# A change to a kernel

A Trainium2 kernel in raw Bass. Each change is traced through the code before it is run; then its result is given, and at the end why.

## The inputs

From the reference program:

~~~python
D_MODEL = 1024
BATCH = 1
SEQ = 512
DEPTH = 1
CONV_WIDTH = D_MODEL
CONV_TAPS = 3
POOL_WIDTH = D_MODEL
POOL_WINDOWS = (2, 4, 8, 16)
N_POOL_GROUPS = len(POOL_WINDOWS)
POOL_GROUP = POOL_WIDTH // N_POOL_GROUPS
N_BRANCHES = 2
IN_COLS = 3 * CONV_WIDTH + POOL_WIDTH + N_BRANCHES * D_MODEL
PEER_HEADS = 8
N_KEYS = 128
N_EXPERTS = N_KEYS * N_KEYS
PEER_TOPK = 16
QUERY_DIM = 256
HALF_QUERY = QUERY_DIM // 2
TOKEN_CHUNK = 128
EPS = 1e-6
kernel_name = "hybrid_shortconv_pool_peer_block"
_drawn_inputs = setup_inputs
def setup_inputs(seed: int = 0) -> dict:
    key = jax.random.key(seed)
    ks = jax.random.split(key, 18)
    f32 = jnp.float32
    L, D = DEPTH, D_MODEL
    nrm = lambda k, shape, sc: (jax.random.normal(k, shape, f32) * sc)
    return {
        "x": jax.random.normal(ks[0], (BATCH, SEQ, D), f32),
        "norm_mix_g": 1.0 + nrm(ks[1], (L, D), 0.02),
        "w_in": nrm(ks[2], (L, D, IN_COLS), D ** -0.5),
        "conv_w": nrm(ks[3], (L, CONV_TAPS, CONV_WIDTH), CONV_TAPS ** -0.5),
        "w_conv_out": nrm(ks[4], (L, CONV_WIDTH, D), CONV_WIDTH ** -0.5),
        "pool_w": nrm(ks[5], (L, N_POOL_GROUPS, POOL_GROUP, POOL_GROUP), POOL_GROUP ** -0.5),
        "pool_scale": 1.0 + nrm(ks[6], (L, POOL_WIDTH), 0.02),
        "w_pool_out": nrm(ks[7], (L, POOL_WIDTH, D), POOL_WIDTH ** -0.5),
        "w_out": nrm(ks[8], (L, D, D), D ** -0.5),
        "norm_ffn_g": 1.0 + nrm(ks[9], (L, D), 0.02),
        "w_query": nrm(ks[10], (L, D, PEER_HEADS * QUERY_DIM), D ** -0.5),
        "sub_keys": nrm(ks[11], (L, PEER_HEADS, 2, N_KEYS, HALF_QUERY), HALF_QUERY ** -0.5),
        "expert_u": nrm(ks[12], (L, N_EXPERTS, D), D ** -0.5),
        "expert_v": nrm(ks[13], (L, N_EXPERTS, D), 0.5),
        "norm_final_g": 1.0 + nrm(ks[14], (D,), 0.02),
    }
def setup_inputs(seed=0):
    import zlib
    import numpy as np
    out = dict(_drawn_inputs(seed))
    spreads = {}
    factors = {}
    for name, (base, spread) in spreads.items():
        noise = np.random.default_rng([zlib.crc32(name.encode()), seed]).standard_normal(out[name].shape)
        drawn = base * np.exp(spread * noise) if base else spread * noise
        out[name] = __import__('jax').numpy.asarray(drawn.astype(out[name].dtype))
    for name, factor in factors.items():
        out[name] = (out[name] * factor).astype(out[name].dtype)
    return out
~~~

## The kernel

This version passes the check below. Parts that the changes do not touch are left out, as marked.

~~~python
from contextlib import ExitStack
import numpy as np
import concourse.bass as bass
import concourse.mybir as mybir
F32, F32R, U32 = mybir.dt.float32, mybir.dt.float32r, mybir.dt.uint32
BF16 = mybir.dt.bfloat16
F16 = mybir.dt.float16
ALU, ACT, AX = mybir.AluOpType, mybir.ActivationFunctionType, mybir.AxisListType
P = 128
T = 512
D = 1024
NB = D // P
# ... lines 13 to 16 left out
TOPK = 16
KEYS = 128
HALVES = 2 * HEADS
CHUNKS = T // P
# ... lines 21 to 25 left out
SLOTS = 4
# ... lines 27 to 32 left out
AT_QUERY = AT_OUT + NB
AT_U = AT_QUERY + HALVES
AT_V = AT_U + KEYS
N_TILES = AT_V + KEYS
GT = P
DT = T - GT
PAIRS = HEADS * TOPK
EXTRA = 24
SHARED = 8
EXTRA_GROUPS = EXTRA // SHARED
EXTRA_LOAD = 4
EXTRA_BANK = (6, 4, 6)
SPREAD = P // SHARED
DU = DT - EXTRA
# ... lines 47 to 52 stand in the diff
PAIRS_OF_HEADS = HEADS // 2
TOPK_STEPS = CHUNKS * PAIRS_OF_HEADS - 4
ONEHOT_AT = TOPK_STEPS + 3
ROUND = 2
TOKENS_PER_ROUND = 64
# ... lines 58 to 63 stand in the diff
MASKS_PER_ROUND = TOKENS_PER_ROUND // MASKED
# ... lines 65 to 77 stand in the diff
EXTRA_SPAN = DT - MASKED * EXTRA_MASK
assert EXTRA_END <= EXTRA_FIRST + 3 * sum(DOTS_ROUND) and EXTRA_MASK > MASKS_PER_ROUND * (ROUNDS - 1)
KEPT_STEPS = 6
assert U_STEPS - KEPT_STEPS >= PLAIN_AT - ROUND and KEPT_STEPS == 6
KEPT_J = DT // P
DOTS_LEFT = U_ROWS - ROWS_V
# ... lines 84 to 92 left out
USES_QUERY = USES_OUT + NB // SLOTS
USES_U = USES_QUERY + HALVES // SLOTS
# ... lines 95 to 98 left out
V_BANK = (6, 4, 0, 2)
# ... lines 100 to 107 left out
def g_pieces(block, m):
    first = G_FIRST[min(block, 2) - 1]
    tiles = E2_BLOCK - first
    done = lambda n: -(-N_PIECES * n // tiles) if n > 0 else 0
    return range(done(m - first), done(m - first + 1))
def u_row(q):
# ... lines 114 to 119 stand in the diff
    def __init__(self, nc, at):
        self.nc, self.at = nc, at
    def __call__(self, name, shape, dtype=F32):
        size = (2 if dtype in (BF16, F16) else 4) * int(np.prod(shape[1:]))
        tensor = self.nc.alloc_sbuf_tensor_at(name, shape, dtype, offset=self.at)
        self.at += -(-size // ALIGN) * ALIGN
        return tensor
class Chain:
    def __init__(self, engine, sem):
        self.engine, self.sem, self.count, self.base = engine, sem, 0, 0
# ... lines 130 to 132 left out
    def leave(self, passes):
        assert self.count == self.per_pass, (self.count, self.per_pass)
        self.base, self.count = self.start + passes * self.per_pass, 0
    def did(self, instruction):
        instruction.then_inc(self.sem, 1)
        self.count += 1
    def wait(self):
        self.engine.wait_ge(self.sem, self.base + self.count)
    def hold(self, carrier):
# ... lines 142 to 148 stand in the diff
        h_at = fixed.at
        h_t = fixed("h_t", [P, NB, T])
        w_raw = fixed("w_raw", [P, SLOTS, D])
        w_hi = fixed("w_hi", [P, SLOTS, D], F32R)
        w_lo = fixed("w_lo", [P, SLOTS, D], F32R)
        xn_at = fixed.at
        xn_hi = fixed("xn_hi", [P, NB, T], F32R)
        xn_lo = fixed("xn_lo", [P, NB, T], F32R)
        scratch_at = fixed.at
        scratch = fixed("scratch", [P, 2, T])
        row_stat_at = fixed.at
        row_stat = fixed("row_stat", [P, T])
        stat = fixed("stat", [P, 5, CHUNKS])
        warm = fixed("warm", [P, 3])
        row_sum = fixed("row_sum", [P, CHUNKS, 2])
        row_norm = fixed("row_norm", [P, 5, CHUNKS])
        ones = fixed("ones", [P, P])
# ... lines 166 to 177 left out
        in_loop = MemoryMap(nc, front.at)
        c_sb = in_loop("c_sb", [P, T])
        z_pad = in_loop("z_pad", [P, TAPS - 1 + T])
        conv = in_loop("conv", [P, 2, T])
        u_f = in_loop("u_f", [P, T])
        p_pad = in_loop("p_pad", [P, PAD + T])
        sums = in_loop("sums", [P, 2, PAD + T])
# ... lines 185 to 190 stand in the diff
        sig_a = gate_loop("sig_a", [P, T])
        sig_b = gate_loop("sig_b", [P, T])
        peer = MemoryMap(nc, fixed.at)
# ... lines 194 to 196 left out
        rest = MemoryMap(nc, peer.at)
# ... lines 198 to 220 left out
        parts = rest("parts", [P, 4, 4, TOPK], U32)
# ... lines 222 to 274 left out
        squares = MemoryMap(nc, xn_at)("squares", [P, NB, T])
        out_sb = MemoryMap(nc, h_at)("out_sb", [P, CHUNKS, D])
# ... lines 277 to 282 stand in the diff
        raw_loaded = [sem(f"raw_loaded{k}") for k in range(SLOTS)]
        half_loaded, half_hi, half_lo = sem("half_loaded"), sem("half_hi"), sem("half_lo")
        hi_done = sem("hi_done")
        lo_done = sem("lo_done")
        job_done = sem("job_done")
        bank_free = [sem(f"bank_free{b}") for b in range(SLOTS)]
        consts = sem("consts")
        squared = sem("squared")
# ... lines 291 to 325 left out
        rows_loaded = [sem(f"rows_loaded{k}") for k in range(ROW_SLOTS)]
# ... lines 327 to 346 left out
        def _(sp):
            def load_raw(source, k, n, slot):
                if not isinstance(n, int) or n >= SLOTS:
                    sp.wait_ge(lo_done, n - SLOTS + 1)
                sp.dma_start(w_raw[:, slot, :], source[ds(k), :, :].rearrange("o p d -> (o p) d")
                             ).then_inc(raw_loaded[slot], 16)
# ... lines 353 to 367 left out
            for k in range(HALVES):
                if k == 2 * SLOTS:
                    sp.wait_ge(job_done, AT_QUERY)
# ... lines 371 to 385 left out
            def load_v_group(g):
                e2 = SLOTS * (g - KEPT_STEPS) % KEYS
                for b in range(SLOTS):
# ... lines 389 to 395 left out
                    if block < U_STEPS // BLOCK:
                        if block == 1 and m == G_FIRST[0]:
                            sp.wait_ge(job_done, AT_V)
# ... lines 399 to 403 left out
            for g in range(U_STEPS):
                if g == BLOCK:
                    sp.wait_ge(job_done, AT_V)
# ... lines 407 to 416 left out
        def _(pool):
# ... lines 418 to 423 left out
            pool.iota(iota_key[:], pattern=[[1, KEYS], [0, 2]], base=0, channel_multiplier=0,
                      allow_small_or_imprecise_dtypes=True).then_inc(consts, 1)
# ... lines 426 to 431 stand in the diff
                                        in_offset=bass.IndirectOffsetOnAxis(ap=index, axis=0)
                                        ).then_inc(rows_loaded[slot], 16)
# ... lines 434 to 440 stand in the diff
                if q == EXTRA_SHOWN + ROW_SLOTS:
                    pool.wait_ge(index_stored, 16)
                    for h in range(EXTRA_GROUPS):
                        pool.dma_start(expert_extra[:, h * SHARED:(h + 1) * SHARED],
                                       index_dram[h * SHARED:(h + 1) * SHARED, :].rearrange(
                                           "t (q j) -> (t q) j", j=SHARED)).then_inc(index_loaded, 16)
                if q == EXTRA_FIRST:
                    pool.wait_ge(index_loaded, 16 * EXTRA_GROUPS)
                if q >= ROW_SLOTS:
                    pool.wait_ge(rows_used, q - ROW_SLOTS + 1)
                pool.sem_inc(wait_carried, 1)
                kind, r = u_row(q)
                gather(u_rows, (expert_extra if kind else expert)[:, r:r + 1], q % ROW_SLOTS)
            for r in range(PAIRS):
                if r < ROW_SLOTS:
                    pool.wait_ge(rows_used, U_ROWS - ROW_SLOTS + r + 1)
                else:
                    pool.wait_ge(v_rows_used, r - ROW_SLOTS + 1)
                pool.sem_inc(wait_carried, 1)
                gather(v_d, expert[:, r:r + 1], r % ROW_SLOTS)
        @block.scalar
        def _(act):
# ... lines 463 to 467 left out
            def split_weight(n, slot, times):
                act.wait_ge(raw_loaded[slot], 16 * times)
                if not isinstance(n, int) or n >= SLOTS:
                    act.wait_ge(job_done, n - SLOTS + 1)
                act.activation(w_hi[:, slot, :], w_raw[:, slot, :], ACT.Copy).then_inc(hi_done, 1)
# ... lines 473 to 475 left out
            def square_x(j):
                act.activation(squares[:, j, :], h_t[:, j, :], ACT.Square).then_inc(squared, 1)
# ... lines 478 to 480 left out
            for j in range(NB):
                if j % (NB // X_PARTS) == 0:
                    act.wait_ge(x_loaded[j * X_PARTS // NB], 16)
                act.activation(xg_hi[j], h_t[:, j, :], ACT.Copy,
                               scale=params[:, COL_G_MIX + j:COL_G_MIX + j + 1]).then_inc(xg_h, 1)
# ... lines 486 to 498 stand in the diff
            split_weight(3, 3, 1)
            act.wait_ge(spread, 1)
            act.activation(row_stat[:], bank[5][:], ACT.Copy).then_inc(spread_copied, 1)
            def norm_block(j):
                act.wait_ge(xn_f, j + 1)
                act.activation(xn_hi[:, j, :], scratch[:, j % 2, :], ACT.Copy).then_inc(xn_h, 1)
            def pool_hi(i):
                act.wait_ge(pf_ready, i + 1)
                act.activation(mix_hi[:, ds(i), :].rearrange("p o t -> p (o t)"), pool_f[:], ACT.Copy
                               ).then_inc(ph_ready, 1)
            def u_high(i):
                act.wait_ge(uf_ready, i + 1)
                act.activation(u_hi[:, ds(i), :].rearrange("p o t -> p (o t)"), u_f[:], ACT.Copy).then_inc(uh_ready, 1)
# ... lines 512 to 522 left out
            with act.Fori(RAW_GROUPS, NB) as i:
                act.wait_ge(job_done, SLOTS * i + 1)
                act.activation(p_pad[:, PAD:], bank[0][:], ACT.Copy).then_inc(p_copied, 1)
                split_weight(SLOTS * i + 4, 0, i + 2)
                act.wait_ge(job_done, SLOTS * i + 2)
                act.activation(c_sb[:], bank[1][:], ACT.Copy).then_inc(c_copied, 1)
                split_weight(SLOTS * i + 5, 1, i + 2)
                pool_hi(i)
                split_weight(SLOTS * i + 6, 2, i + 2)
                split_weight(SLOTS * i + 7, 3, i + 2)
                u_high(i)
            for g in range(N_POOL):
                act.wait_ge(job_done, AT_POOL + g + 1)
                for jo in range(2):
                    j = 2 * g + jo
# ... lines 538 to 543 stand in the diff
                    act.activation(sig[:], bank[b][:], ACT.Sigmoid).then_inc(sigmoids, 1)
                    split_weight(SLOTS * i + (AT_GATE + SLOTS + b), b, i + (NB + 3))
                for b in (2, 3):
                    split_weight(SLOTS * i + (AT_GATE + SLOTS + b), b, i + (NB + 3))
                act.wait_ge(gf_ready, i + 1)
                act.activation(merged_hi[:, ds(i), :], scratch[:, 0, :], ACT.Copy).then_inc(gh_ready, 1)
            load_root_table(2)
            with act.Fori(0, NB // SLOTS) as i:
                for b in range(SLOTS):
                    split_weight(SLOTS * i + (AT_OUT + SLOTS + b), b, i + (2 * NB + 3))
                    act.wait_ge(h_ready, SLOTS * i + (b + 1))
                    act.activation(scratch[:, b % 2, :], h_t[:, ds(SLOTS * i + b), :], ACT.Square).then_inc(squared, 1)
                    act.activation(xn_hi[:, ds(SLOTS * i + b), :], h_t[:, ds(SLOTS * i + b), :], ACT.Copy,
                                   scale=params[:, ds(SLOTS * i + (COL_G_FFN + b))]).then_inc(xg_h, 1)
# ... lines 558 to 562 left out
            def query_tile(i, b):
                act.wait_ge(job_done, SLOTS * i + (AT_QUERY + b + 1))
# ... lines 565 to 582 left out
            for j in range(NB):
# ... lines 584 to 586 left out
                else:
                    act.wait_ge(job_done, AT_QUERY + HALVES)
                act.activation(xn_hi[:, j, :], xn_full[:, j, :], ACT.Copy).then_inc(xn_h, 1)
            query_tile(HALVES // SLOTS - 1, SLOTS - 1)
            copy_scores(HALVES // SLOTS - 1, SLOTS - 1)
            for k in range(2):
                act.wait_ge(x_turned, k + 1)
                act.activation(x_tok[:, k * T:(k + 1) * T], bank[4 + k][:], ACT.Copy).then_inc(x_tok_ready, 1)
            def gelu_tile(step, b):
                act.wait_ge(job_done, SLOTS * step + (AT_U + b + 1))
                stored = not isinstance(step, int) or step < U_STEPS - KEPT_STEPS
                to = act_out[:, b, :]
                if not isinstance(step, int) or 0 < step < U_STEPS - KEPT_STEPS:
                    act.wait_ge(act_stored[b // 2], 16 * step)
                elif step == U_STEPS - 1:
                    act.wait_ge(act_stored[b // 2], 16 * (U_STEPS - KEPT_STEPS))
                elif not stored:
                    to = kept_at(step - (U_STEPS - KEPT_STEPS), b)
                if not stored and step == U_STEPS - KEPT_STEPS:
                    whole = KEPT_J - 1
                    act.activation(to[:, whole, DU - whole * P:], ones[:, 0:EXTRA], ACT.Copy).then_inc(ones_set, 1)
                    act.activation(to[:, 0:whole, :], bank[b][:, GT:GT + whole * P].rearrange("p (j t) -> p j t", t=P),
                                   ACT.Gelu).then_inc(ones_set, 1)
                    act.wait_ge(ones_set, 2 * b + 3)
                    act.activation(to[:, whole, 0:DU - whole * P], bank[b][:, GT + whole * P:T - EXTRA], ACT.Gelu
                                   ).then_inc(act_ready, 1)
                else:
                    if not stored and step < U_STEPS - 1:
                        act.activation(to[:, DU:], ones[:, 0:EXTRA], ACT.Copy).then_inc(ones_set, 1)
                        act.wait_ge(ones_set, SLOTS * (step - (U_STEPS - KEPT_STEPS) + 1) + b + 2)
                    act.activation(to[:, 0:DU], bank[b][:, DENSE], ACT.Gelu).then_inc(act_ready, 1)
                split_weight(SLOTS * step + (AT_U + SLOTS + b), b, step + (AT_U // SLOTS + 2))
                if stored and b % 2 == 1:
                    act.wait_ge(act_ready, SLOTS * step + (b + 1))
                    act.dma_start(act_dram[ds(SLOTS // 2 * step + b // 2), :, :].rearrange("o p t -> (o p) t"),
                                  act_out[:, b - 1:b + 1, :].rearrange("p b t -> p (b t)")
                                  ).then_inc(act_stored[b // 2], 16)
            def copy_g(s, q, scale):
                k, t = q // 8, TOKENS_PER_GROUP * (q % 8)
                if q % 8 == 0 and (not isinstance(s, int) or s > 0):
# ... lines 627 to 635 left out
            def load_extra(k):
                tokens = slice(EXTRA_LOAD * k, EXTRA_LOAD * (k + 1))
# ... lines 638 to 648 left out
            def lay_extra(h):
                tokens = xn_full[:, :, T - EXTRA + h * SHARED:T - EXTRA + (h + 1) * SHARED]
# ... lines 651 to 665 left out
            for b in range(SLOTS):
                gelu_tile(0, b)
                if b < EXTRA_GROUPS:
                    copy_extra(b)
            with act.Fori(1, TOPK_STEPS) as step:
                for b in range(SLOTS):
                    gelu_tile(step, b)
            for b in range(SLOTS // 2):
                gelu_tile(TOPK_STEPS, b)
            act.wait_ge(shifted, 1)
            for c in range(CHUNKS):
                act.activation(best[:, c, :, :], best[:, c, :, :], ACT.Exp, scale=stat[:, 3, c:c + 1]
                               ).then_inc(exp_ready, 1)
            for b in range(SLOTS // 2, SLOTS):
                gelu_tile(TOPK_STEPS, b)
            for b in range(SLOTS):
                gelu_tile(TOPK_STEPS + 1, b)
            for b in range(SLOTS // 2):
                gelu_tile(TOPK_STEPS + 2, b)
# ... lines 685 to 690 left out
            act.sem_inc(g_copied, SLOTS)
# ... lines 692 to 729 left out
            act.activation(gain[:], gain[:], ACT.Copy, scale=-0.5 / D).then_inc(gain_scaled, 1)
# ... lines 731 to 736 left out
            for c in range(CHUNKS):
# ... lines 738 to 744 left out
                act.activation(row_norm[:, 1, c:c + 1], row_norm[:, 0, c:c + 1], ACT.Sqrt, scale=1.0 / D
# ... lines 746 to 752 left out
        @block.tensor
        def _(pe):
# ... lines 755 to 762 stand in the diff
                pe.wait_ge(bank_free[b], uses)
                for k in range(NB):
                    if halves and k == NB // 2:
                        pe.wait_ge(lo_done, n + 1)
                    if parts is not None:
                        pe.wait_ge(parts, base + k + 1)
                    hi, lo = k_block(w_hi, b, k), k_block(w_lo, b, k)
                    out = bank[b][:, tokens]
                    x_hi, x_lo = (x[k] if isinstance(x, list) else x[:, k, tokens] for x in (act_hi, act_lo))
                    pe.matmul(out, hi, x_hi, start=k == 0, stop=False)
                    pe.matmul(out, hi, x_lo, start=False, stop=False)
                    last = pe.matmul(out, lo, x_hi, start=False, stop=k == NB - 1)
                    if used is not None and k < NB - 1:
                        last.then_inc(used, 1)
                last.then_inc(job_done, 1)
            def sum_squares(to, source, j):
                for c in range(CHUNKS):
                    last = pe.matmul(bank[to][:, c * NB + j:c * NB + j + 1], source[:, c * P:(c + 1) * P],
                                     ones[:, 0:1], start=True, stop=True)
                last.then_inc(summed, 1)
# ... lines 783 to 799 left out
            for g in range(N_POOL):
                pe.wait_ge(lo_done, AT_POOL + g + 1)
                if g >= 2:
                    pe.wait_ge(ml_ready, 2 * (g - 1))
                for jo in range(2):
                    to = bank[4 + 2 * (g % 2) + jo]
                    for ki in range(2):
# ... lines 807 to 810 left out
                        last = pe.matmul(to[:], lo, x_hi, start=False, stop=ki == 1)
                last.then_inc(job_done, 1)
# ... lines 813 to 822 left out
            def score(i, b):
                pe.wait_ge(q_ready, SLOTS * i + (b + 1))
                for c in range(CHUNKS):
                    last = pe.matmul(bank[4 + b][:, c * KEYS:(c + 1) * KEYS], q_sb[:, b, c * P:(c + 1) * P],
                                     keys_t[:, ds(SLOTS * i + b), :].rearrange("p o n -> p (o n)"),
                                     start=True, stop=True)
                last.then_inc(scored, 1)
# ... lines 830 to 857 left out
            for k in range(2):
                for j in range(4 * k, 4 * k + 4):
                    last = pe.transpose(bank[4 + k][:, (j - 4 * k) * P:(j - 4 * k + 1) * P], xn_full[:, j, 0:GT],
# ... lines 861 to 868 stand in the diff
                    for j in range(SLOTS * k, SLOTS * (k + 1)):
                        last = pe.transpose(bank[EXTRA_BANK[h] + k][:, (j - SLOTS * k) * P:(j - SLOTS * k + 1) * P],
                                            x_extra[h][:, j, :], ident[:])
                    last.then_inc(extra_turned, 1)
            for b in range(SLOTS):
                u_tile(0, b, xn_l if b == 0 else None)
                if b < EXTRA_GROUPS:
                    if b == 0:
                        pe.wait_ge(scores_ready, HALVES)
                    elif b == 1:
                        pe.wait_ge(x_tok_ready, 2)
# ... lines 880 to 886 stand in the diff
                u_tile(ONEHOT_AT - 1, b)
            pe.wait_ge(x_tok_ready, 2)
            pe.wait_ge(gates_ready, 1)
            for k, tensor in enumerate((e1, e2, best)):
                for c in range(1, CHUNKS):
                    last = pe.transpose(bank[4 + k][:, (c - 1) * P:c * P],
                                        tensor[:, c, :, :].rearrange("p h r -> p (h r)"), ident[:])
                last.then_inc(turned, 1)
            for b in range(SLOTS // 2, SLOTS):
                u_tile(ONEHOT_AT - 1, b)
            pe.sem_inc(onehots_used, SLOTS)
            def onehot_round(s, last_round=False):
                for b in range(ROUND * SLOTS):
                    u_tile(ROUND * s + (ONEHOT_AT + b // SLOTS), b % SLOTS)
                    for q in (2 * b, 2 * b + 1):
# ... lines 902 to 904 left out
                        if last_round and q // SLOTS >= EXTRA_MASK % MASKS_PER_ROUND:
                            held, parts = masks_x[q // 4 % 2], EXTRA_PARTS
                        else:
                            held, parts = masks[q // 4 % 2], GATE_PARTS
                        for t in range(TOKENS_PER_GROUP):
                            pair, lane = divmod(TOKENS_PER_GROUP * (q % 4) + t, 2)
                            for k in range(parts):
                                last = pe.matmul(bank[4 + q % SLOTS][:, t * KEYS:(t + 1) * KEYS],
                                                 held[:, 0, pair, :, lane], held[:, 1 + k, pair, :, lane],
                                                 start=k == 0, stop=k == parts - 1)
                        last.then_inc(onehots_used, 1)
# ... lines 916 to 921 left out
            def v_ready(g, b):
                pe.wait_ge(lo_done, SLOTS * g + (AT_V + b + 1))
# ... lines 924 to 931 left out
            def v_tile(g, b):
                v_ready(g, b)
                for c in range(1, CHUNKS):
                    for half in range(2):
                        last = v_half(c, half, b)
                last.then_inc(job_done, 1)
            def residual(c, half):
                for k in range(SLOTS):
                    last = pe.matmul(bank[V_BANK[c] + half][:, k * P:(k + 1) * P],
# ... lines 941 to 960 left out
            for c in range(1, CHUNKS):
                for half in range(2):
                    for b in range(SLOTS - FINAL_TILES, SLOTS):
                        last = v_half(c, half, b, final=b == SLOTS - 1)
                    last.then_inc(acc_done, 1)
        @block.vector
# ... lines 967 to 976 stand in the diff
                sums = sums[:, 0:CHUNKS * NB].rearrange("p (c j) -> p c j", j=NB)[:, :, 0:columns]
                chain.did(dve.tensor_reduce(total, sums, AX.X, ALU.add))
                chain.wait()
                dve.tensor_scalar(var, total, 1.0 / D, EPS, ALU.mult, ALU.add).then_inc(var_ready, 1)
# ... lines 981 to 983 left out
                chain.did(dve.tensor_tensor(t, y, y, ALU.mult))
# ... lines 985 to 992 left out
                dve.tensor_tensor(row_stat[:].rearrange("p (c t) -> p c t", c=CHUNKS),
                                  ident[:].unsqueeze(1).broadcast_to(diagonal),
                                  t.unsqueeze(2).broadcast_to(diagonal), ALU.mult).then_inc(diag_ready, 1)
            def norm_full(base, gain_col, j):
                if j >= 2:
                    dve.wait_ge(xn_l, base + j - 1)
                dve.scalar_tensor_tensor(scratch[:, j % 2, :], h_t[:, j, :],
                                         params[:, gain_col + j:gain_col + j + 1], bank[5][:],
                                         ALU.mult, ALU.mult).then_inc(xn_f, 1)
            def norm_low(base, j):
                dve.wait_ge(xn_h, base + j + 1)
                dve.tensor_tensor(xn_lo[:, j, :], scratch[:, j % 2, :], xn_hi[:, j, :].bitcast(F32),
                                  ALU.subtract).then_inc(xn_l, 1)
            for b in range(SLOTS):
                dve.sem_inc(bank_free[b], 1)
            dve.wait_ge(params_loaded, 16)
            for j in range(NB):
                dve.wait_ge(xg_h, j + 1)
                dve.scalar_tensor_tensor(xg_lo[j], h_t[:, j, :], params[:, COL_G_MIX + j:COL_G_MIX + j + 1],
                                         xg_hi[j].bitcast(F32), ALU.mult, ALU.subtract).then_inc(xg_l, 1)
                if j == 0:
# ... lines 1014 to 1029 stand in the diff
                else:
                    add.then_inc(added, 1)
            split_weight(2, 2)
# ... lines 1033 to 1035 left out
            split_weight(3, 3)
            dve.wait_ge(spread_copied, 1)
            def pool_block(i, window):
                dve.wait_ge(p_copied, i + 1)
                dve.sem_inc(bank_free[0], 1)
# ... lines 1041 to 1052 left out
                dve.tensor_tensor(pool_f[:, 0:window], edge[:, 0:window], p_pad[:, PAD:PAD + window],
                                  ALU.subtract).then_inc(pf_ready, 1)
# ... lines 1055 to 1059 left out
            def conv_block(i, raw=False):
                tap = lambda k: params[:, ds(TAPS * i + (COL_CONV + k))]
                dve.wait_ge(c_copied, i + 1)
                dve.sem_inc(bank_free[1], 1)
                dve.wait_ge(job_done, SLOTS * i + 3)
# ... lines 1065 to 1067 left out
                dve.sem_inc(bank_free[2], 1)
# ... lines 1069 to 1078 left out
                dve.wait_ge(job_done, SLOTS * i + 4)
                chain.wait()
                dve.tensor_tensor(u_f[:], bank[3][:], conv[:, 0, :], ALU.mult).then_inc(uf_ready, 1)
            def conv_low(i):
                split_weight(SLOTS * i + 7, 3)
                dve.wait_ge(uh_ready, i + 1)
                dve.sem_inc(bank_free[3], 1)
# ... lines 1086 to 1095 left out
            def scaled_p(i):
                dve.wait_ge(job_done, SLOTS * i + 1)
                dve.tensor_tensor(p_pad[:, PAD:], bank[0][:], row_stat[:], ALU.mult).then_inc(p_copied, 1)
            def scaled_c(i):
                dve.wait_ge(job_done, SLOTS * i + 2)
                dve.tensor_tensor(c_sb[:], bank[1][:], norm_sq[:], ALU.mult).then_inc(c_copied, 1)
# ... lines 1102 to 1149 left out
            with dve.Fori(0, NB) as i:
                chain.enter(i, 2)
                for b in range(2):
                    dve.wait_ge(sigmoids, 2 * i + (b + 1))
                    dve.sem_inc(bank_free[b], 1)
                    split_weight(SLOTS * i + (AT_GATE + SLOTS + b), b)
                for b, sig in ((2, sig_a), (3, sig_b)):
                    dve.wait_ge(job_done, SLOTS * i + (AT_GATE + b + 1))
# ... lines 1158 to 1160 left out
                    dve.sem_inc(bank_free[b], 1)
                dve.tensor_tensor(scratch[:, 0, :], sig_a[:], sig_b[:], ALU.add).then_inc(gf_ready, 1)
                dve.wait_ge(gh_ready, i + 1)
                dve.tensor_tensor(merged_lo[:, ds(i), :], scratch[:, 0, :], merged_hi[:, ds(i), :].bitcast(F32),
                                  ALU.subtract).then_inc(gl_ready, 1)
            chain.leave(NB)
            chain.did(dve.memset(row_stat[:], 0.0))
            with dve.Fori(0, NB // SLOTS) as i:
                chain.enter(i, SLOTS)
                for b in range(SLOTS):
                    block_j = h_t[:, ds(SLOTS * i + b), :].rearrange("p o t -> p (o t)")
                    dve.wait_ge(job_done, SLOTS * i + (AT_OUT + b + 1))
                    dve.tensor_tensor(block_j, bank[b][:], block_j, ALU.add).then_inc(h_ready, 1)
                    split_weight(SLOTS * i + (AT_OUT + SLOTS + b), b)
                    dve.wait_ge(squared, SLOTS * i + (NB + b + 1))
                    dve.sem_inc(bank_free[b], 1)
                    chain.wait()
                    chain.did(dve.tensor_tensor(row_stat[:], row_stat[:], scratch[:, b % 2, :], ALU.add))
                    dve.wait_ge(xg_h, SLOTS * i + (NB + b + 1))
                    dve.scalar_tensor_tensor(xn_lo[:, ds(SLOTS * i + b), :].rearrange("p o t -> p (o t)"), block_j,
                                             params[:, ds(SLOTS * i + (COL_G_FFN + b))],
                                             xn_hi[:, ds(SLOTS * i + b), :].rearrange("p o t -> p (o t)").bitcast(F32),
                                             ALU.mult, ALU.subtract).then_inc(xg_l, 1)
            chain.leave(NB // SLOTS)
            chain.wait()
            dve.sem_inc(h_ready, 1)
            dve.wait_ge(summed, 2)
            inverse_rms(bank[7], 1)
# ... lines 1189 to 1195 stand in the diff
                row = lambda k: scores[:, c, 4 * i + k, :]
                top = lambda u: best[:, c, 2 * i + u, :]
                index = lambda half, u: top_i[:, keep, half, v, u, :]
# ... lines 1199 to 1235 left out
            def decode(c, heads, keep, split):
# ... lines 1237 to 1261 left out
                for count in (8, 4, 2):
                    chain.wait()
                    low, high = (found[:, :, at:at + count, :] for at in (0, count))
# ... lines 1265 to 1269 left out
            def q_split(i, b):
                dve.wait_ge(q_ready, SLOTS * i + b + 1)
                dve.sem_inc(bank_free[b], 1)
# ... lines 1273 to 1276 left out
            for j in range(NB):
                dve.scalar_tensor_tensor(xn_full[:, j, :], h_t[:, j, :], params[:, COL_G_FFN + j:COL_G_FFN + j + 1],
                                         row_stat[:], ALU.mult, ALU.mult).then_inc(xn_f, 1)
# ... lines 1280 to 1288 left out
            def dot(r, slot, times):
                dve.wait_ge(rows_loaded[slot], 16 * times)
                dve.scalar_tensor_tensor(rows[:, slot, :], rows[:, slot, :], 1.0, x_tok[:], ALU.mult, ALU.mult,
                                         accum_out=dots[:, ds(r)]).then_inc(rows_used, 1)
            def dot_extra(r, slot, times):
                dve.wait_ge(rows_loaded[slot], 16 * times)
# ... lines 1295 to 1297 left out
            def u_dots(first, count):
                for q in range(first, first + count):
                    kind, r = u_row(q)
                    if q == EXTRA_FIRST:
                        dve.wait_ge(x_extra_ready, 2 * EXTRA_GROUPS)
                    (dot_extra if kind else dot)(r, q % ROW_SLOTS, q // ROW_SLOTS + 1)
# ... lines 1304 to 1319 left out
            dve.scalar_tensor_tensor(expert[:], flat(e2), float(KEYS), flat(e1), ALU.mult, ALU.add
                                     ).then_inc(experts_ready, 1)
            rows_done = 0
            for n in range(1, TOPK_STEPS):
                chunk, i = 1 + n // PAIRS_OF_HEADS, n % PAIRS_OF_HEADS
                at = (1 - n // 2 % 2, n % 2)
                a, b, c, d = of(u_split, n)
                if n % 2 == 0:
# ... lines 1328 to 1338 stand in the diff
                                     ).then_inc(last_ready_index, 1)
            over_ranks = lambda tensor: tensor[:].unsqueeze(3).broadcast_to([P, CHUNKS, HEADS, TOPK])
            chain.did(dve.tensor_copy(denom[:].unsqueeze(3), best[:, :, :, 0:1]))
            chain.wait()
            dve.tensor_tensor(best[:], best[:], over_ranks(denom), ALU.subtract).then_inc(shifted, 1)
            def before_masks(n):
                first = rows_done + sum(DOTS_BEFORE[:n])
                u_split(TOPK_STEPS + n // SLOTS, n % SLOTS)
                u_dots(first, DOTS_BEFORE[n])
# ... lines 1348 to 1354 left out
            dve.tensor_tensor(best[:], best[:], over_ranks(denom), ALU.mult).then_inc(gates_ready, 1)
# ... lines 1356 to 1362 left out
            def mask_gates(n, gates, held, parts):
                shape = [P, MASKED // 2, KEYS, 2]
                dve.wait_ge(keys_masked, n + 1)
                for k in range(parts):
                    spread = gates[:, k].rearrange("p (s x) -> p s x", x=2).unsqueeze(2).broadcast_to(shape)
                    last = dve.tensor_tensor(held[:, 1 + k], held[:, parts], spread, ALU.mult)
                last.then_inc(masks_ready, 1)
            def extra_gates():
                last, plain, extra = slice(DT - EXTRA_SPAN, DT), slice(DT - EXTRA_SPAN, DT - EXTRA), slice(DT - EXTRA, DT)
# ... lines 1372 to 1384 left out
            def dve_round(s):
                for b in range(ROUND * SLOTS):
# ... lines 1387 to 1389 left out
                    if n < DT // MASKED:
                        tokens = slice(MASKED * n, MASKED * (n + 1))
                        if n < EXTRA_MASK:
                            gates, held, parts = gate_b[:, :, tokens], masks[n % 2], GATE_PARTS
                        else:
                            at = MASKED * (n - EXTRA_MASK)
                            gates, held, parts = gate_x[:, :, at:at + MASKED], masks_x[n % 2], EXTRA_PARTS
# ... lines 1397 to 1423 left out
            def mask_a(g, b):
# ... lines 1425 to 1431 left out
                if b == 0 and g % BLOCK == 0:
                    block = g // BLOCK
                    dve.wait_ge(g_loaded[block % 2], 16 * N_PIECES * sum(
# ... lines 1435 to 1438 left out
                if g == 0:
                    dve.tensor_tensor(a_f[:, b % 2, :].rearrange("p (j c t) -> p j c t", j=KEPT_J, t=PIECE),
                                      source.rearrange("p j (c t) -> p j c t", t=PIECE),
                                      gates.rearrange("p (j c) t -> p j c t", j=KEPT_J), ALU.mult).then_inc(af_ready, 1)
# ... lines 1443 to 1454 left out
            def v_row(r, slot, times):
                dve.wait_ge(rows_loaded[slot], 16 * times)
# ... lines 1457 to 1484 left out
            for c in range(CHUNKS):
# ... lines 1486 to 1498 left out
                dve.tensor_scalar(factor, n, -3.0 * D, y, ALU.add, ALU.mult).then_inc(row_factor, 1)
# ... lines 1500 to 1502 left out
def tiles(w):
# ... lines 1504 to 1506 left out
def kernel(x, norm_mix_g, w_in, conv_w, w_conv_out, pool_w, pool_scale, w_pool_out, w_out, norm_ffn_g,
# ... lines 1508 to 1516 left out
    arrays = {
# ... lines 1518 to 1527 left out
        "v": a["expert_v"][0].reshape(KEYS, KEYS, D).transpose(1, 0, 2),
        "u_rows": a["expert_u"][0].reshape(KEYS, KEYS, D).transpose(1, 0, 2),
        "gain": np.broadcast_to(a["norm_final_g"], (P, D)),
# ... lines 1531 to 1533 left out
    aps = [nc.dram_tensor(k, v.shape, F32, kind="ExternalInput").ap() for k, v in arrays.items()]
    out = nc.dram_tensor("out", (P, CHUNKS, D), F32, kind="ExternalOutput").ap()
    act_dram = nc.dram_tensor("act_dram", (KEYS // 2, P, 2 * DT), F32, kind="Internal").ap()
# ... lines 1537 to 1542 stand in the diff
~~~

## The check

Each version is built for the chip and then run in the instruction-level simulator with its race detector on. The run must end, and the outputs must be finite and agree with the reference within bounds. A version can fail by a data race, a semaphore race, a deadlock, NaN or inf, wrong values, a read of memory that it has not written, or a refusal by the build. The simulator fills memory that was never written with NaN and refuses most reads of bytes that still belong to an earlier tile.

## Change 1, to the kernel above

~~~diff
--- before.py
+++ after.py
@@ -47,6 +47,7 @@
 DENSE = slice(GT, T - EXTRA)
 U_ROWS = PAIRS + EXTRA
 ROW_SLOTS = 4
+LOW_SLOTS = 2
 TOP_A, LOW_B = 4, 4
 WIDE = TOP_A * TOPK
 CANDS = WIDE + (TOPK - TOP_A) * LOW_B
@@ -58,6 +59,7 @@
 ROUNDS = DT // TOKENS_PER_ROUND
 PLAIN_AT = ONEHOT_AT + ROUND * ROUNDS
 U_STEPS = KEYS // SLOTS
+N_LOW = 2 * (TOPK_STEPS - 1)
 TOKENS_PER_GROUP = 4
 GROUPS_PER_ROUND = TOKENS_PER_ROUND // TOKENS_PER_GROUP
 MASKED = 16
@@ -65,13 +67,13 @@
 GATE_PARTS = 2
 EXTRA_PARTS = 3
 GATE_SCALE = 2.0 ** 15
-DOTS_TOPK = 1
+DOTS_TOPK = 2
 DOTS_BEFORE = (1, 1, 1, 1, 1, 1, 1, 2, 1, 1, 1, 1)
-DOTS_ROUND = (1, 1, 1, 2, 1, 1, 1, 2)
-DOTS_PLAIN = (2, 2, 2, 2)
-ROWS_V = (DOTS_TOPK * (TOPK_STEPS // 2 - 1) + sum(DOTS_BEFORE) + ROUNDS * sum(DOTS_ROUND)
+DOTS_ROUND = (1, 1, 1, 1, 1, 1, 1, 2)
+DOTS_PLAIN = (2, 2, 1, 2)
+ROWS_V = (DOTS_TOPK * (TOPK_STEPS - 2) + sum(DOTS_BEFORE) + ROUNDS * sum(DOTS_ROUND)
           + (U_STEPS - 1 - PLAIN_AT) * sum(DOTS_PLAIN))
-EXTRA_FIRST = DOTS_TOPK * (TOPK_STEPS // 2 - 1) + sum(DOTS_BEFORE)
+EXTRA_FIRST = DOTS_TOPK * (TOPK_STEPS - 2) + sum(DOTS_BEFORE)
 EXTRA_END = EXTRA_FIRST + EXTRA
 EXTRA_SHOWN = EXTRA_FIRST - sum(DOTS_BEFORE) + ROW_SLOTS
 EXTRA_MASK = (DT - EXTRA) // MASKED
@@ -114,6 +116,8 @@
     if EXTRA_FIRST <= q < EXTRA_END:
         return True, q - EXTRA_FIRST
     return False, q if q < EXTRA_FIRST else q - EXTRA
+def low_tile(k):
+    return SLOTS * (k // 2 + 2) + 2 * (k % 2) + 1
 def ds(i, n=1):
     return bass.ds(i, n)
 class MemoryMap:
@@ -142,7 +146,7 @@
         self.wait()
         self.engine.sem_inc(carrier, 1)
 def build(nc, x_t, params_d, w_in_d, pool_d, gate_d, w_out_d, query_d, keys_d, u_d, v_d, u_rows, gain_d, out_d,
-          act_dram, g_dram, index_dram, extra_dram):
+          act_dram, g_dram, index_dram, extra_dram, low_dram):
     ctx = ExitStack()
     with ctx:
         fixed = MemoryMap(nc, -(-nc.sbuf_base // ALIGN) * ALIGN)
@@ -185,6 +189,9 @@
         pool_f = in_loop("pool_f", [P, T])
         edge = in_loop("edge", [P, PAD])
         norm_sq = in_loop("norm_sq", [P, T])
+        low_raw = in_loop("low_raw", [P, LOW_SLOTS, D])
+        low_part = in_loop("low_part", [P, LOW_SLOTS, D], F32R)
+        assert in_loop.at <= nc.sbuf_usable_end
         gate_loop = MemoryMap(nc, front.at)
         merged_hi = gate_loop("merged_hi", [P, NB, T], F32R)
         merged_lo = gate_loop("merged_lo", [P, NB, T], F32R)
@@ -277,6 +284,11 @@
         bank = [ctx.enter_context(nc.psum_tensor(f"bank{b}", [P, T], F32)) for b in range(8)]
         def sem(name):
             return ctx.enter_context(nc.semaphore(name))
+        low_raw_loaded = [sem(f"low_raw_loaded{k}") for k in range(LOW_SLOTS)]
+        minus_high = sem("minus_high")
+        low_summed = [sem(f"low_summed{k}") for k in range(LOW_SLOTS)]
+        low_stored = [sem(f"low_stored{k}") for k in range(LOW_SLOTS)]
+        low_loaded = [sem(f"low_loaded{k}") for k in range(SLOTS // 2)]
         x_loaded = [sem(f"x_loaded{k}") for k in range(X_PARTS)]
         params_loaded = sem("params_loaded")
         keys_loaded = sem("keys_loaded")
@@ -426,6 +438,30 @@
             pool.wait_ge(consts, 6)
             pool.affine_select(out=ident[:], in_=ident[:], compare_op=ALU.not_equal, fill=1.0, base=0,
                                pattern=[[-1, P]], channel_multiplier=1).then_inc(consts, 1)
+            def load_low(k):
+                slot, times = k % LOW_SLOTS, k // LOW_SLOTS
+                if times > 0:
+                    pool.wait_ge(low_stored[slot], 16 * times)
+                pool.dma_start(low_raw[:, slot, :], u_d[low_tile(k)]).then_inc(low_raw_loaded[slot], 16)
+            def sum_low(k):
+                slot, times = k % LOW_SLOTS, k // LOW_SLOTS
+                pool.wait_ge(low_raw_loaded[slot], 16 * (times + 1))
+                pool.tensor_scalar(low_part[:, slot, :], low_raw[:, slot, :], -1.0, None, ALU.mult
+                                   ).then_inc(minus_high, 1)
+                pool.wait_ge(minus_high, k + 1)
+                pool.dma_start(low_part[:, slot, :], u_d[low_tile(k)], accum_op=ALU.add).then_inc(low_summed[slot], 16)
+            def store_low(k):
+                slot, times = k % LOW_SLOTS, k // LOW_SLOTS
+                pool.wait_ge(low_summed[slot], 16 * (times + 1))
+                pool.dma_start(low_dram[k], low_part[:, slot, :]).then_inc(low_stored[slot], 16)
+            pool.wait_ge(job_done, SLOTS)
+            for k in range(N_LOW + 2):
+                if k >= 2:
+                    store_low(k - 2)
+                if 1 <= k <= N_LOW:
+                    sum_low(k - 1)
+                if k < N_LOW:
+                    load_low(k)
             def gather(table, index, slot):
                 pool.indirect_dma_start(out=rows[:, slot, :], out_offset=None,
                                         in_=table.rearrange("a p d -> (a p) d"),
@@ -434,7 +470,15 @@
             pool.wait_ge(experts_ready, 1)
             pool.wait_ge(x_turned, 2)
             pool.wait_ge(extra_turned, 2 * EXTRA_GROUPS)
+            def load_low_part(k):
+                pool.wait_ge(job_done, AT_U + low_tile(k) - SLOTS + 1)
+                pool.dma_start(w_lo[:, low_tile(k) % SLOTS, :], low_dram[k]).then_inc(low_loaded[k % 2], 16)
             for q in range(U_ROWS):
+                if q >= ROW_SLOTS and (q - ROW_SLOTS) % DOTS_TOPK == 0:
+                    step = (q - ROW_SLOTS) // DOTS_TOPK + 3
+                    for n in range(1, 4) if q == ROW_SLOTS else (step,) if step < TOPK_STEPS else ():
+                        load_low_part(2 * n - 2)
+                        load_low_part(2 * n - 1)
                 if q == EXTRA_SHOWN:
                     pool.wait_ge(last_ready_index, 1)
                     pool.dma_start(index_dram, expert_last[P - EXTRA:, :]).then_inc(index_stored, 16)
@@ -486,13 +530,11 @@
                 if j == 0:
                     act.wait_ge(half_loaded, 16)
                     act.activation(w_hi[:, 0, 0:HALF], w_raw[:, 0, 0:HALF], ACT.Copy).then_inc(half_hi, 1)
-                if j == 1:
+                if j == NB // 2 - 1:
                     act.wait_ge(raw_loaded[0], 16)
                     act.activation(w_hi[:, 0, HALF:], w_raw[:, 0, HALF:], ACT.Copy).then_inc(hi_done, 1)
-                    square_x(0)
-                    square_x(1)
             split_weight(1, 1, 1)
-            for j in range(2, NB):
+            for j in range(NB):
                 square_x(j)
             split_weight(2, 2, 1)
             root(1)
@@ -538,6 +580,8 @@
                     act.activation(mix_hi[:, j, :], bank[4 + 2 * (g % 2) + jo][:], ACT.Copy,
                                    scale=params[:, COL_SCALE + j:COL_SCALE + j + 1]).then_inc(mh_ready, 1)
                 split_weight(AT_GATE + g, g, NB + 2)
+            for k in range(LOW_SLOTS):
+                act.wait_ge(low_stored[k], 16 * len(range(k, N_LOW, LOW_SLOTS)))
             with act.Fori(0, NB) as i:
                 for b, sig in ((0, sig_a), (1, sig_b)):
                     act.wait_ge(job_done, SLOTS * i + (AT_GATE + b + 1))
@@ -755,8 +799,11 @@
             def k_block(tensor, slot, k):
                 return tensor[:, slot, k * P:(k + 1) * P]
             def tile_product(n, b, uses, act_hi, act_lo, parts=None, base=0, tokens=slice(0, T), used=None,
-                             halves=False):
-                if halves:
+                             halves=False, whole=None):
+                if whole is not None:
+                    pe.wait_ge(hi_done, n + 1)
+                    pe.wait_ge(*whole)
+                elif halves:
                     pe.wait_ge(half_lo, 1)
                 else:
                     pe.wait_ge(lo_done, n + 1)
@@ -861,8 +908,9 @@
                                         ident[:])
                 last.then_inc(x_turned, 1)
             score(last_group, SLOTS - 1)
-            def u_tile(step, b, parts=None):
-                tile_product(SLOTS * step + (AT_U + b), b, step + (USES_U + 1), xn_hi, xn_lo, parts, NB, tokens=DENSE)
+            def u_tile(step, b, parts=None, low=False):
+                tile_product(SLOTS * step + (AT_U + b), b, step + (USES_U + 1), xn_hi, xn_lo, parts, NB, tokens=DENSE,
+                             whole=(low_loaded[b // 2], 16 * step - 16) if low and b % 2 == 1 else None)
             def turn_extra(h):
                 pe.wait_ge(extra_laid, h + 1)
                 for k in range(2):
@@ -880,7 +928,12 @@
                     else:
                         pe.wait_ge(x_extra_ready, 2)
                     turn_extra(b)
-            with pe.Fori(1, ONEHOT_AT - 1) as step:
+            for b in range(SLOTS):
+                u_tile(1, b)
+            with pe.Fori(2, TOPK_STEPS + 1) as step:
+                for b in range(SLOTS):
+                    u_tile(step, b, low=True)
+            with pe.Fori(TOPK_STEPS + 1, ONEHOT_AT - 1) as step:
                 for b in range(SLOTS):
                     u_tile(step, b)
             for b in range(SLOTS // 2):
@@ -967,10 +1020,10 @@
         def _(dve):
             chain = Chain(dve, dve_step)
             norms = [0]
-            def split_weight(n, slot):
+            def split_weight(n, slot, tiles=1):
                 dve.wait_ge(hi_done, n + 1)
                 dve.tensor_tensor(w_lo[:, slot, :], w_raw[:, slot, :], w_hi[:, slot, :].bitcast(F32),
-                                  ALU.subtract).then_inc(lo_done, 1)
+                                  ALU.subtract).then_inc(lo_done, tiles)
             def inverse_rms(sums, columns):
                 norms[0] += 1
                 var, rt, y, t, total = (stat[:, k, :] for k in range(5))
@@ -1014,16 +1067,15 @@
                     dve.wait_ge(half_hi, 1)
                     dve.tensor_tensor(w_lo[:, 0, 0:HALF], w_raw[:, 0, 0:HALF], w_hi[:, 0, 0:HALF].bitcast(F32),
                                       ALU.subtract).then_inc(half_lo, 1)
-                if j == 1:
+                if j == NB // 2 - 1:
                     dve.wait_ge(hi_done, 1)
                     dve.tensor_tensor(w_lo[:, 0, HALF:], w_raw[:, 0, HALF:], w_hi[:, 0, HALF:].bitcast(F32),
                                       ALU.subtract).then_inc(lo_done, 1)
-                    dve.wait_ge(squared, 2)
-                    chain.did(dve.tensor_tensor(squares[:, 0, :], squares[:, 0, :], squares[:, 1, :], ALU.add))
             split_weight(1, 1)
-            for j in range(2, NB):
+            for j in range(1, NB):
                 dve.wait_ge(squared, j + 1)
-                chain.wait()
+                if j > 1:
+                    chain.wait()
                 add = dve.tensor_tensor(squares[:, 0, :], squares[:, 0, :], squares[:, j, :], ALU.add)
                 if j < NB - 1:
                     chain.did(add)
@@ -1189,7 +1241,10 @@
             def u_split(step, b):
                 dve.wait_ge(act_ready, SLOTS * step + (b + 1))
                 dve.sem_inc(bank_free[b], 1)
-                split_weight(SLOTS * step + (AT_U + SLOTS + b), b)
+                from_memory = lambda group, b: 2 <= group <= TOPK_STEPS and b % 2 == 1
+                if not from_memory(step + 1, b):
+                    last = from_memory(step + 1, b - 1) if b > 0 else from_memory(step, SLOTS - 1)
+                    split_weight(SLOTS * step + (AT_U + SLOTS + b), b, 2 if last else 1)
             def search(c, i, at, splits):
                 keep, v = at
                 rows_of = [(k, k // 2, k % 2) for k in range(4)]
@@ -1328,11 +1383,12 @@
                     search(chunk, i, at, [a, b, c, d])
                     if n == 2:
                         dve.wait_ge(x_tok_ready, 2)
-                    u_dots(rows_done, DOTS_TOPK)
-                    rows_done += DOTS_TOPK
                 else:
                     search(chunk, i, at, [a, b, c, none])
                     decode(chunk, 2 * (i - 1), at[0], d)
+                if n >= 2:
+                    u_dots(rows_done, DOTS_TOPK)
+                    rows_done += DOTS_TOPK
             chain.wait()
             dve.scalar_tensor_tensor(expert_last[:], e2[:, CHUNKS - 1, :, :].rearrange("p h r -> p (h r)"), float(KEYS),
                                      e1[:, CHUNKS - 1, :, :].rearrange("p h r -> p (h r)"), ALU.mult, ALU.add
@@ -1537,6 +1593,7 @@
     g_dram = nc.dram_tensor("g_dram", (P, N_PIECES, KEYS, PIECE), F32, kind="Internal").ap()
     index_dram = nc.dram_tensor("index_dram", (EXTRA, PAIRS), mybir.dt.uint32, kind="Internal").ap()
     extra_dram = nc.dram_tensor("extra_dram", (EXTRA, PAIRS), F32, kind="Internal").ap()
-    build(nc, *aps, out, act_dram, g_dram, index_dram, extra_dram)
+    low_dram = nc.dram_tensor("low_dram", (N_LOW, P, D), F32R, kind="Internal").ap()
+    build(nc, *aps, out, act_dram, g_dram, index_dram, extra_dram, low_dram)
     got = run_bass_kernel_spmd(nc, [arrays], core_ids=[0]).results[0]["out"]
     return np.ascontiguousarray(got.transpose(1, 0, 2)).reshape(1, T, D)
~~~

### Trace

Step 1, inventory in diff order.
- Constants: LOW_SLOTS=2, N_LOW=2*(TOPK_STEPS-1), DOTS_TOPK 2, smaller DOTS_ROUND and DOTS_PLAIN, new ROWS_V and EXTRA_FIRST.
- `low_tile` and parameter `low_dram`.
- SBUF: `low_raw`, `low_part` (F32R) at the end of `in_loop`, with an assert.
- Nine semaphores: low_raw_loaded, minus_high, low_summed, low_stored, low_loaded.
- Pool: load, negate, accumulate and store of 22 low parts; later `load_low_part` into w_lo inside the gather loop.
- ACT: squares moved after split_weight(1,1,1); second half of w_hi slot 0 moved from j=1 to j=3; waits on low_stored before the gate loop.
- PE: `whole` path in tile_product, `low` in u_tile, loops split at 2 and TOPK_STEPS+1.
- DVE: split_weight increments by `tiles`; the square sum regrouped; u_split skips tiles; two dots on every n>=2.
- DRAM tensor low_dram, F32R.

Step 2, constants. CHUNKS=4 and PAIRS_OF_HEADS=4, so TOPK_STEPS=12, ONEHOT_AT=15, ROUNDS=6, PLAIN_AT=27, U_STEPS=32, N_LOW=22. EXTRA_FIRST=2*10+13=33, EXTRA_END=57, EXTRA_SHOWN=24. ROWS_V=20+13+6*9+4*7=115 of 152. The assert needs 57 <= 33+27=60 and EXTRA_MASK=22 > 20; both hold. The dot loop calls u_dots for n=2..11, ten times two, giving 20, which matches. DOTS_LEFT becomes 37; its user is left out.

Step 3, tile numbers. low_tile(0)=9, low_tile(1)=11, low_tile(2)=13, low_tile(21)=4*12+3=51. These are groups 2..12, b=1 and 3. `from_memory` selects 2<=group<=12 with odd b: the same set. PE uses low for Fori(2,13), odd b: the same set again.

Step 4, does lo_done stay in count? u_split(1,0) handles tile 8 with +1. Tile 9 is skipped. Tile 10 has from_memory(2,1) true, so +2. Tile 11 is skipped. Tile 12, at u_split(2,0), tests from_memory(2,3), true, so +2. At u_split(12,0), tile 52 tests from_memory(12,3), so +2. Tile 53 then gives +1. The count catches up at each even tile, and a wait on lo_done >= n+1 for an even or later tile sees the exact number.
The overview page of the Trainium skill speaks of compute semaphores moving by 1, while the printed `act.sem_inc(g_copied, SLOTS)` moves one by 4; that is a sequencer instruction, so the +2 on a tensor_tensor stays a small risk.

Step 5, could w_raw be overwritten before ACT reads a skipped tile? load_raw for tile 13 waits for lo_done to cover tile 9, which the +2 of tile 10 gives. That split waited for `hi_done, n + 1`, a cumulative count that includes tile 9's ACT copy. Closed.

Step 6, w_lo slots. load_low_part(0) waits job_done >= AT_U+6, so tile 5, the last reader of slot 1, is done. DVE's write of tile 5 preceded that read through lo_done. The DMA increments low_loaded[0]; PE at step 2, b=1 waits `16 * step - 16`=16. At step 12 it waits 176=16*11. Part 2 goes out only after job_done of tile 9, which itself waited for part 0, so no two transfers of one semaphore are in flight. This matches the DMA page of the Trainium skill, which says that one semaphore shared by two transfers in flight can mislead. The next DVE write of slot 1, tile 53, waits hi_done, which waits job_done of tile 49. Closed.

Step 7, can PE read w_hi early without lo_done? `pe.wait_ge(hi_done, n + 1)` covers it. ACT rewrites the slot after job_done. DVE no longer reads w_hi for those tiles.

Step 8, deadlock on the Pool queue. Gathers q=0..3 go without row waits. At q=4, parts 0..5 go out, the last waiting for tile 15 (group 3). Group 2 needs parts 0 and 1, group 3 needs 2 and 3, all ahead on Pool. DVE at n=2 and n=3 uses dots 0..3, already gathered. Gathers 4 and 5 then need rows_used 1 and 2. At q=6, parts 6 and 7 wait for group 4, which needs parts 4 and 5 (sent) and u_split(3). DVE at n=4 uses dots 4 and 5, sent before q=6. A middle trip, q=12: step 7, parts 12 and 13 for group 8, waiting for group 7, whose parts went at q=10. The last, q=20: step 11, parts 20 and 21 for group 12, waiting for group 11; dots 18 and 19 of n=11 are already issued. At q=22 step=12 adds nothing. q=23 waits rows_used 20, met after n=11. q=24 waits last_ready_index, which follows n=11 on DVE and needs only 20 dots. No cycle.
The raw loads: tile 15 waits for tile 12's split, at u_split(2,0), which needs gelu(2,0) and raw 12, both earlier. ACT's gelu_tile(2,3) waits behind that without a ring.

Step 9, the early Pool phase. Trip k=0: load 0. k=1: sum 0, load 1. k=2: store 0, sum 1, load 2 waiting low_stored[0] >= 16. The negate of part 2 comes after that wait, so low_part is free; low_raw's reader was awaited through minus_high. The accumulate follows minus_high >= k+1, and the store follows low_summed, so the accumulating DMA has no rival on its bytes. k=23 stores part 21. ACT waits 16*11 on both low_stored semaphores; the count agrees.
Are the last stores before the reads of low_dram? Pool does not wait on them, but ACT does before the gate loop, and experts_ready and job_done follow from ACT's later work. Closed.

Step 10, space. in_loop before was about 20.8 KB, plus 16384 gives about 37.1 KB; gate_loop is 36864 bytes. front is left out, so the total cannot be formed; the assert guards the end. Overlap with merged_lo and sig is held by ACT's waits, and DVE's gate writes follow sigmoids. Whether raw x tiles lie under the new buffers is not printed; `pool.wait_ge(job_done, SLOTS)` orders the phase behind the first group.

Step 11, operand rules. Pool has tensor_scalar from SBUF to SBUF: no PSUM. The DMA page states that accumulate and cast are both SWDGE and that a float32r destination always casts; every such DMA here is on Pool. The value is raw - round(raw), as in DVE's subtract. If the cast were applied to the source before the add, the low part would become zero; the Trainium skill does not say. That is the main doubt on values.

Step 12, squares. ACT writes squares 0..7 after split_weight(1,1,1). DVE at j=1 waits squared >= 2 and has no earlier partial; j=2..7 chain. chain.did runs 6 times, as before. The hi half at j=3 waits raw_loaded[0]; PE's k=4 waits lo_done 1, supplied from DVE's j=3. No ring.

Step 13, u_split with symbolic steps would trouble the chained comparison. The printed callers pass integers, and dve_round slices with n; the plain-step caller is left out.

Step 14, weighing. No printed line gives a failure. The riskiest new access is the DMA into w_lo, closed by the job_done wait before it and `pe.wait_ge(*whole)` after it. Remaining doubt: the accumulating cast to float32r, then hidden users of the dot counts. The forecast is a pass.

Verdict before the run: it passes the check (chance of passing: 70 in 100).

### Result

The version passed the check. It also gave the right result on a Trainium2 chip.

## Why change 1 passed

A near version read memory that it had not written, or went out of bounds:

~~~text
RuntimeError: Attempt to read data for sbuf tensor low_raw_80 (id: 37) accessed memory that's potentially conflicting with
  - low_part_81 (line 131, 
~~~

From that version to this one (the hunks that bear on the fault; 13 others are left out):

~~~diff
--- before.py
+++ after.py
@@ -194,7 +190,6 @@
         edge = in_loop("edge", [P, PAD])
         norm_sq = in_loop("norm_sq", [P, T])
-        low_at = in_loop.at
         low_raw = in_loop("low_raw", [P, LOW_SLOTS, D])
-        low_part = MemoryMap(nc, low_at)("low_part", [P, LOW_SLOTS, D], F32R)
+        low_part = in_loop("low_part", [P, LOW_SLOTS, D], F32R)
         assert in_loop.at <= nc.sbuf_usable_end
         gate_loop = MemoryMap(nc, front.at)
@@ -459,13 +454,13 @@
                 slot, times = k % LOW_SLOTS, k // LOW_SLOTS
                 pool.wait_ge(low_summed[slot], 16 * (times + 1))
-                pool.dma_start(low_dram[k], low_raw[:, slot, :]).then_inc(low_stored[slot], 16)
+                pool.dma_start(low_dram[k], low_part[:, slot, :]).then_inc(low_stored[slot], 16)
             pool.wait_ge(job_done, SLOTS)
             for k in range(N_LOW + 2):
+                if k >= 2:
+                    store_low(k - 2)
+                if 1 <= k <= N_LOW:
+                    sum_low(k - 1)
                 if k < N_LOW:
                     load_low(k)
-                if 1 <= k <= N_LOW:
-                    sum_low(k - 1)
-                if k >= 2:
-                    store_low(k - 2)
             def gather(table, index, slot):
                 pool.indirect_dma_start(out=rows[:, slot, :], out_offset=None,
~~~

The change holds because the two stages of a low part have separate bytes and one name each. `low_part = in_loop("low_part", [P, LOW_SLOTS, D], F32R)` gives the negated, accumulated value memory of its own beside `low_raw`. `store_low` then reads `low_part[:, slot, :]`, the tensor that `sum_low` wrote, after waiting on `low_summed`.

The near version placed `low_part` with `MemoryMap(nc, low_at)` on top of `low_raw`, and its store read `low_raw[:, slot, :]` after `sum_low` had written those bytes as `low_part`. The message names exactly these two: a read of `low_raw` that conflicts with `low_part`. The message is cut off, so the reading instruction is likely, not certain, the store DMA: no `low_part` write precedes the first `sum_low` read.

The deciding rule comes from the message and the check: most reads through one SBUF tensor of bytes last written through another are refused.

The two tensors of two slots of 4096 bytes take 8192 plus 8192, which is 16384 bytes; the near version's slot count is not printed.

Reuse stays ordered: `load_low` waits for `low_stored[slot]`, and the moved `store_low` stands before `load_low` in the loop, so with two slots the store it waits for is already issued.

The trace in hindsight. The forecast was right. Recounted: 22 parts, ROWS_V 115, 57 against 60, 176 = 16*11, 9 semaphores, 36864 bytes.

Step 9 carries the case: it orders negate, accumulate, store and reload of one slot. It treats `low_raw` and `low_part` as separate without quoting the allocation that makes them so, and step 14 ranks the `w_lo` load as riskiest instead.

Settled by the run, on the chip too: the +2 of step 4, the accumulate into float32r in step 11 to within the check's bounds, the deadlock of step 8, and space in step 10. How the cast and add are ordered inside the DMA is not isolated by it.

Steps 10 and 13 rested partly on left-out lines (`front`, the plain-step caller).

To carry over. When a change stages data through two SBUF tensors of different dtype, check that each later read uses the name that last wrote its bytes; the simulator refuses most reads through an overlapping other tensor.
